# A change to a kernel

A Trainium2 kernel in raw Bass. Each change is traced through the code before it is run; then its result is given, and at the end why.

## The inputs

From the reference program:

~~~python
D_MODEL = 1024
BATCH = 1
SEQ = 256
DEPTH = 2
WINDOWS = (128, 512, 2048)
DILATIONS = (1, 4, 16)
N_GROUPS = 3
HEADS_PER_GROUP = 8
HEAD_DIM = 128
N_ATTN_HEADS = N_GROUPS * HEADS_PER_GROUP
ATTN_OUT_WIDTH = HEADS_PER_GROUP * HEAD_DIM
QKV_WIDTH = N_GROUPS * 3 * HEADS_PER_GROUP * HEAD_DIM
NUM_BUCKETS = 32
MAX_DISTANCE = 2048
LRU_WIDTH = D_MODEL
LRU_BLOCKS = 4
LRU_BLOCK_WIDTH = LRU_WIDTH // LRU_BLOCKS
LRU_CONV_WIDTH = 4
LRU_C = 8.0
D_FF = 3 * D_MODEL
FFN_CONV_WIDTH = 3
RMS_EPS = 1e-6
NEG_INF = -1e30
N_ATTN_LAYERS = (DEPTH + 1) // 2
N_LRU_LAYERS = DEPTH // 2
DEPTH_2 = 1
CTX_LEN = 256
GRID_W = 64
N_HEADS_GDN = 4
N_HEADS_RET = 4
W_GDN = N_HEADS_GDN * HEAD_DIM
W_RET = N_HEADS_RET * HEAD_DIM
MIX_WIDTH = W_GDN + W_RET
IN_COLS = 4 * W_GDN + 4 * N_HEADS_GDN + 4 * W_RET
CONV_K = 5
CHUNK = 64
D_FF_2 = ((8 * D_MODEL + 3 * 256 - 1) // (3 * 256)) * 256
ROPE_THETA = 10000.0
ROPE_SEQ_PAIRS = 16
ROPE_ROW_PAIRS = 24
ROPE_COL_PAIRS = 24
NORM_EPS = 1e-6
def setup_inputs(seed=0):
    out = dict(first_inputs(seed))
    for name, value in second_inputs(seed + 1).items():
        if name != "x":
            out[name + "_2"] = value
    return out
def setup_inputs(seed=0):
    import zlib
    import numpy as np
    out = dict(_drawn_inputs(seed))
    spreads = {}
    factors = {'lru_ga_b': 8.0,
     'lru_gx_b': 8.0,
     'ada_b_2': 3.05,
     'norm_mix_g_2': 3.425,
     'norm_ffn_g_2': 3.069,
     'gdn_a_log_2': 3.271,
     'gdn_norm_g_2': 8.0,
     'ret_norm_g_2': 6.952}
    for name, (base, spread) in spreads.items():
        noise = np.random.default_rng([zlib.crc32(name.encode()), seed]).standard_normal(out[name].shape)
        drawn = base * np.exp(spread * noise) if base else spread * noise
        out[name] = jnp.asarray(drawn.astype(out[name].dtype))
    for name, factor in factors.items():
        out[name] = (out[name] * factor).astype(out[name].dtype)
    return out
~~~

## The kernel

This version passes the check below. Parts that the changes do not touch are left out, as marked.

~~~python
from contextlib import ExitStack
import numpy as np
import concourse.bass as bass
from concourse import mybir
F32 = mybir.dt.float32
F32R = mybir.dt.float32r
ALU = mybir.AluOpType
ACT = mybir.ActivationFunctionType
AX = mybir.AxisListType
P = 128
D = 1024
KT = D // P
TT = 2
S = TT * P
EPS = 1e-6
NS = 3
SLOT = 4096
HD_SCALE = float(P) ** -0.5
GROUPS = 3
HEADS = 8
# ... lines 21 to 30 left out
H4 = 4
NG = 16
TT2 = 4
BLK = 32
NB = P // BLK
# ... lines 36 to 66 left out
    last = order.index(("S", HEADS - 1, 0))
# ... lines 68 to 78 left out
WIN_Q, WIN_K, WIN_V, WIN_Z, WIN_RQ, WIN_RK, WIN_RV, WIN_RG = range(8)
# ... lines 80 to 83 left out
def build_program(nc, A, out):
    ctx = ExitStack()
    with ctx:
# ... lines 87 to 89 left out
        def S_(name):
            if name not in sems:
                sems[name] = ctx.enter_context(nc.semaphore(name))
            return sems[name]
# ... lines 94 to 106 left out
        rsq = sb("rsq", [P, 32])
# ... lines 108 to 116 left out
        ps = ctx.enter_context(nc.psum_tensor("ps", [P, 8, 512], F32))
        table = nc.dram_tensor("distance_tables", [HEADS, GROUPS * WLEN], F32)
        matrices = nc.dram_tensor("matrices", [2, P, TT2, H4, P], F32)
# ... lines 120 to 135 left out
        V = region(6144, TT, GROUPS, 4, P)
# ... lines 137 to 158 left out
        def landed(pe, chunk):
            i = POSITION[chunk]
            pe.wait_ge(S_(f"landed{i % NS}"), 16 * (i // NS + (i % NS > 0)))
# ... lines 162 to 168 left out
        class Norm:
# ... lines 170 to 180 left out
            def scale(self, dve, t):
                c = slice(self.col + t, self.col + t + 1)
                dve.wait_ge(S_("norm_rstd"), TT * self.index + t + 1)
# ... lines 184 to 195 left out
            def tensor(self, pe, rows=range(TT)):
                for t in rows:
                    for k in range(KT):
                        if k % 4 == 0:
                            pe.wait_ge(S_("norm_scaled"), 2 * (TT * self.index + t) + k // 4 + 1)
# ... lines 201 to 206 left out
            def evacuate(self, eng, which, ks=range(KT)):
                first = KT * self.index
                for k in ks:
                    if which == 0:
                        eng.wait_ge(S_("norm_transposed"), KT // 2 * self.index + (k // 2 if self.paired else k % 2 + k // 4 * 2) + 1)
# ... lines 212 to 226 left out
            def column_done(self, eng, k):
                eng.wait_ge(S_("norm_out_vector"), KT * self.index + (k | 1 if self.paired else k) + 1)
            def done(self, eng):
                self.column_done(eng, KT - 1)
        def rstd(pool, name, index, col):
            for t in range(TT):
                c = slice(col + t, col + t + 1)
                mean = smallp[:, 32 + col + t:33 + col + t]
                pool.wait_ge(S_(name + "_squared"), 2 * (TT * index + t) + 1)
# ... lines 236 to 238 left out
                pool.wait_ge(S_(name + "_squared"), 2 * (TT * index + t) + 2)
# ... lines 240 to 262 left out
        def low_ahead(dve, n):
            dve.wait_ge(S_("high_ahead"), ahead.index(n) + 1)
# ... lines 265 to 275 left out
        def low_parts(dve, end):
            for n in range(units_split["low"], end):
                _, weights, inputs, _ = UNITS[n]
                dve.wait_ge(S_("high_parts"), n + 1)
                if n not in ahead:
                    last = low_weights(dve, n)
                if inputs is not None:
                    last = nc.vector.tensor_tensor(parts[:, n % NPARTS, 1, D:D + S], inputs, parts[:, n % NPARTS, 0, D:D + S], ALU.subtract)
                last.then_inc(S_("low_parts"), 1)
            units_split["low"] = max(units_split["low"], end)
# ... lines 286 to 290 left out
        class SplitUp:
# ... lines 292 to 303 left out
            def scalar(self, act, j):
                self.done(act, j)
                b = self.bank(j)
                nc.scalar.activation(up_sum[j % 2], ps[:, b:b + 4, S:2 * S], ACT.Copy).then_inc(S_("up_half"), 1)
# ... lines 308 to 332 left out
        class SplitAttention:
# ... lines 334 to 344 left out
            def at(self, i, n):
# ... lines 346 to 386 left out
        class SplitLru:
# ... lines 388 to 393 left out
            def at(self, n):
# ... lines 395 to 505 left out
        class Residual:
# ... lines 507 to 513 left out
            def step(self, t, half):
                return 2 * (TT * self.index + t) + half + 1
            def square(self, act, t):
                for half in range(2):
                    self.y_ready(act, t, half)
                    nc.scalar.activation(xn[:, t, columns(half)], ps[:, 2 * t + half, :], ACT.Square, scale=D ** -0.5,
# ... lines 520 to 530 left out
            def add(self, dve, t):
                if self.normed:
                    c = slice(self.col + t, self.col + t + 1)
                    dve.wait_ge(S_("out_rstd"), TT * self.index + t + 1)
# ... lines 535 to 542 left out
            def pool(self, pool):
                rstd(pool, "out", self.index, self.col)
# ... lines 545 to 566 left out
        LATENT = tuple(range(TT, 2 * TT))
# ... lines 568 to 570 left out
        w_rk = SplitTokens(("win", WIN_RK, 0), (0, 1, 2, 3), (0, 1, 2, 3))
        w_q = SplitHeads(("win", WIN_Q, 0), (4, 5, 6, 7), False)
        w_z = SplitTokens(("win", WIN_Z, 0), LATENT, (0, 1))
        w_rq = SplitTokens(("win", WIN_RQ, 0), LATENT, (2, 3))
        w_rg = SplitTokens(("win", WIN_RG, 0), LATENT, (0, 1))
# ... lines 576 to 592 left out
        kn = region(6144, TT2, H4, P)
# ... lines 594 to 597 left out
        rk = region(23040, TT2, H4, P)
# ... lines 599 to 603 left out
        qT = beside_conv[:, :, S:2 * S]
# ... lines 605 to 608 left out
        EX = region(31584, 5, TT2, NG)
        absc = region(31904, 8, 64)
        inverse_rows = region(30208, 2, TT2 * H4, BLK)
# ... lines 612 to 617 left out
        HB = TT2 * H4
        blocks = row.rearrange("p a (i j) -> p (a i) j", j=BLK)
        blocks_flat = row.rearrange("p a b -> p (a b)")
        block_tmp = region(31904, 256)
        turned_flat = region(32160, BLK * BLK)
        turned_blocks = region(32160, BLK, BLK)
# ... lines 624 to 635 left out
        Yc = [row[:, 0, 128 * l:128 * l + H4 * (BLK << l)].rearrange("p (h n) -> p h n", h=H4) for l in range(LEVELS)]
        AB_BANK, SUMS_BANK = 0, 7
        ab_row = row[0:16, 1, :]
        AB = ps[:, AB_BANK, 0:64].rearrange("p (t c) -> p t c", t=TT2)
        CONV = list(range(4, 12)) + list(range(4))
        def conv_source(i):
            h = (w_k, w_v, w_q)[i // H4]
            return h, h.out(i % H4)
        TRANS_BANK = {"kn": (0, 1, 2, 3), "knT": (0, 1, 2, 3), "v": (4, 5, 6, 7), "qn": (6, 7), "qnT": (4, 5),
                      "rkT": (2, 3, 4, 5), "rqT": (6, 7)}
        TRANS = [(what, t) for what in TRANS_BANK for t in (range(TT2) if len(TRANS_BANK[what]) == TT2 else LATENT)]
        ON_VECTOR = ("kn", "qn")
        def turned_bank(n):
            what, t = TRANS[n]
            banks = TRANS_BANK[what]
            return banks[t - (TT2 - len(banks))]
        def trans_done(eng, what, t):
            mine = what in ON_VECTOR
            n = TRANS.index((what, t))
            eng.wait_ge(S_("trans_v" if mine else "trans_a"), sum((w in ON_VECTOR) == mine for w, _ in TRANS[:n + 1]))
        def B4(b):
            return ps[:, b, :].rearrange("p (h d) -> p h d", h=H4)
        NORMED = [n for n, (what, t) in enumerate(TRANS) if what in ON_VECTOR]
        def length_at(n):
            what, t = TRANS[n]
            return 8 + t * 4 if what == "kn" else (t - TT) * 4
        TILE_OF = ((0, 1, 2, 3), (1, 0, 3, 2))
        STEPS = len(TILE_OF[0])
        DIRS = (0, 1)
        def nth(step, d):
            return 2 * step + d + 1
        def later(step, d):
            return nth(step - 2, d)
        def column_tiles(l):
            w = BLK << l
# ... lines 671 to 674 left out
        def compact(bank, l, rows, h=None):
            w = BLK << l
# ... lines 677 to 689 left out
        u0 = w_k.first
        ORDER = attention_order()
        proj = [c for c in ORDER if c[0] in "VK"]
        UNIT = {c: 2 * i for i, c in enumerate(proj)}
        CHUNK = {c: i for i, c in enumerate(proj)}
        NINTH_ASIDE = (0, 1, 2, 3, 4, 5)
        def turned_probs(head, group, at, count):
            if group == 2 and head in NINTH_ASIDE:
                return ps[:, 5, 384:512]
            return ps[:, 6 + group % 2, at * P:(at + count) * P]
        block = ctx.enter_context(nc.Block())
        @block.sync
        def _(sp):
            for t in range(TT):
                sp.dma_start(x[:, t, :], A["x"][t * P:(t + 1) * P, :]).then_inc(S_(f"x_in{t}"), 16)
            def first_chunk(n):
                sp.dma_start(ring[:, 0, n * D:(n + 1) * D], A["W"][0, :, n * D:(n + 1) * D]).then_inc(S_(f"first_chunk{n}"), 16)
            sp.dma_start(cst[:, :, :], A["cst"][:, 0:6, :]).then_inc(S_("cst_in"), 16)
            first_chunk(0)
            sp.dma_start(par[:, :], A["par"]).then_inc(S_("par_in"), 16)
            for n in range(1, 4):
                first_chunk(n)
            for s in range(1, NS):
                sp.dma_start(ring[:, s, :], A["W"][s]).then_inc(S_(f"landed{s}"), 16)
            tables = GROUPS * WLEN
            sp.wait_ge(S_("table"), 1)
            for g in range(GROUPS):
                sp.dma_start(table.ap()[:, g * WLEN:(g + 1) * WLEN], wtab[32 * g:32 * g + HEADS, :]).then_inc(S_("table_out"), 16)
            sp.dma_start(sel[:, :], A["sel"]).then_inc(S_("sel_in"), 16)
            sp.wait_ge(S_("table_out"), 16 * GROUPS)
            for h in range(HEADS):
                skew = bass.AP(table, h * tables, [[1, P], [WLEN, GROUPS], [1, S]])
                sp.dma_start(bias[:, h, :, :], skew).then_inc(S_("bias_in"), 16)
            def load(i):
                sp.wait_ge(S_("chunk_used"), i - NS + 1)
                sp.dma_start(ring[:, i % NS, :], A["W"][i]).then_inc(S_(f"landed{i % NS}"), 16)
            def rounds(first, end):
                with sp.Fori(first, end) as r:
                    for s in range(NS):
                        sp.wait_ge(S_("chunk_used"), NS * (r - 1) + s + 1)
                        sp.dma_start(ring[:, s, :], A["W"][r * NS + s]).then_inc(S_(f"landed{s}"), 16)
# ... lines 731 to 744 stand in the diff
            w_rg.done(sp)
            for b in range(NB):
                sp.dma_start(inverse_rows[b * BLK:(b + 1) * BLK, 1, :, :],
                             block_inverses.ap()[1, b, :, :, :].rearrange("n i j -> i n j")).then_inc(S_("inverse_rows_in"), 16)
            resume = -(-begin_rows // NS)
            for i in range(begin_rows, resume * NS):
                load(i)
            rounds(resume, NCH // NS)
            for i in range(NCH // NS * NS, NCH):
                load(i)
            for t in range(TT):
                sp.wait_ge(S_("final"), 2 * t + 1)
                sp.dma_start(out[t * P:(t + 1) * P, columns(0)], xn[:, t, columns(0)]).then_inc(S_("stored"), 16)
            sp.wait_ge(S_("stored"), 16 * 2 * TT)
        @block.gpsimd
        def _(pool):
# ... lines 761 to 787 left out
            def inverse_length(i):
                n = NORMED[i]
                r = rsq[:, length_at(n):length_at(n) + H4]
# ... lines 791 to 793 left out
                nc.gpsimd.tensor_tensor(r, r, smallp[:, 31:32].to_broadcast([P, H4]), ALU.pow).then_inc(S_("lengths_r"), 1)
# ... lines 795 to 800 left out
            def decayed_keys(kind, step, d, dst, keys, sem):
                t = TILE_OF[d][step]
                c = 8 * kind + 4 * d
                factor = by_head(EX[:, C_LT if d else C_GT, t, c:c + 4])
                nc.gpsimd.tensor_tensor(dst[d], keys[:, t, :, :], factor, ALU.mult).then_inc(sem, 1)
# ... lines 806 to 817 left out
            pool.wait_ge(S_("EX"), 1)
            pool.wait_ge(S_("tok_vector"), TT2)
            w_rg.done(pool)
            for step in range(STEPS - 1):
                for d in DIRS:
                    if step:
                        pool.wait_ge(S_("rdS"), nth(step - 1, d))
                    decayed_keys(1, step, d, rkdec, rk, S_("rkdec"))
# ... lines 826 to 833 left out
            for d in DIRS:
                decayed_keys(0, 0, d, kdec, kn, S_("kdec"))
            late_decay(2)
            for step in range(1, STEPS):
                if step < STEPS - 1:
                    for d in DIRS:
                        pool.wait_ge(S_("dS"), nth(step - 1, d))
                        decayed_keys(0, step, d, kdec, kn, S_("kdec"))
# ... lines 842 to 850 left out
        def _(act):
# ... lines 852 to 856 left out
            high_parts(act, qkv0.at(0, 1))
            act.wait_ge(S_("par_in"), 16)
            n_mix0.evacuate(act, 0, range(0, 2))
            high_parts(act, qkv0.at(0, 2))
            n_mix0.evacuate(act, 0, range(2, 4))
            high_parts(act, qkv0.at(0, 3))
            n_mix0.evacuate(act, 0, range(4, 6))
            high_parts(act, qkv0.at(0, 4))
            n_mix0.evacuate(act, 0, range(6, 8))
            nc_a.activation(small[:, 64:80], pcol("cond", 0, 16), ACT.Tanh, scale=0.5).then_inc(S_("cond_tanh"), 1)
            def ada_rows(i):
# ... lines 868 to 870 left out
                nc_a.activation(row[:, i % 2, :], ps[:, ada_bank(i), :], ACT.Copy).then_inc(S_("ada_row_out"), 1)
            for kind, a, g in scalar_order():
                if kind in "VK":
                    i = CHUNK[(kind, a, g)]
                    for n in range(2):
# ... lines 876 to 883 left out
                        if kind == "V":
                            if a == 1:
                                act.wait_ge(S_("head_out"), 4)
                            dst = V[:, n, g, :, :].rearrange("p a b -> p (a b)")
                        else:
                            if a >= 2:
                                act.wait_ge(S_("scores"), 2 * a - 2)
                            dst = QKb[a % 2][:, g, 2 * n:2 * n + 2, :].rearrange("p a b -> p (a b)")
                            if n == 0:
                                dst = dst.rearrange("p (t q) -> p t q", q=P)[:, :, ::-1]
                                src = src.rearrange("p (t q) -> p t q", q=P)
                        nc_a.activation(dst, src, ACT.Copy).then_inc(S_("proj_out"), 1)
                    high_parts(act, qkv0.at(i, 7))
                    if (kind, a, g) == ("K", 0, 0):
                        act.wait_ge(S_("lam_abs"), 1)
                        nc_a.activation(tmpc[:, 0:8], tmpc[:, 0:8], ACT.Exp).then_inc(S_("lam_exp"), 1)
# ... lines 900 to 916 left out
                elif kind == "T":
                    if a:
                        act.wait_ge(S_("head_out"), a)
                    for n, m in ((0, 4), (1, 4), (2, 1)):
                        act.wait_ge(S_("pT"), 3 * a + n + 1)
                        src = turned_probs(a, n, 0, m).rearrange("p (a b) -> p a b", a=m)
                        nc_a.activation(PT[:, 4 * n:4 * n + m, :], src, ACT.Copy).then_inc(S_("pT_out"), 1)
                else:
                    act.wait_ge(S_("head_out"), a + 1)
                    nc_a.activation(oT[:, a, :].rearrange("p (t q) -> p t q", t=2)[:, :, ::-1], ps[:, 7, 0:S].rearrange("p (t q) -> p t q", t=2), ACT.Copy).then_inc(S_("oT"), 1)
            def gated_ffn(layer, up):
                for j in range(12):
# ... lines 929 to 933 left out
                    for n in range(4):
                        ft = 2 * j + n % 2 + FT * (n // 2)
                        last = nc_a.activation(u[j % 2][:, n, :], up_sum[j % 2][:, n, :], ACT.Identity,
                                               scale=pcol("ffn_conv_w", (layer * 3 + 2) * 48 + ft), bias=pcol("ffn_conv_b", layer * 48 + ft))
                    last.then_inc(S_("tap"), 1)
                    high_parts(act, up.upto(j) + 2)
                    act.wait_ge(S_("conv"), 12 * layer + j + 1)
# ... lines 941 to 966 left out
            def lru_taps(i):
                lin1.done(act, 2 * i + 2)
                for n in range(2):
                    ft = 2 * i + n
                    nc_a.activation(xc[:, ft, :], ps[:, 4 + i, n * S:(n + 1) * S], ACT.Identity,
                                    scale=pcol("lru_conv_w", 24 + ft), bias=pcol("lru_conv_b", ft)).then_inc(S_("lru_tap"), 1)
            def lru_gates(i):
                act.wait_ge(S_("lgate"), i + 1)
                for n in range(2):
                    ft = 2 * i + n
                    nc_a.activation(tr[:, ft, :], ps[:, 2 * (i % 2), n * S:(n + 1) * S], ACT.Tanh, scale=0.5, bias=small[:, 112 + ft:113 + ft])
                    nc_a.activation(ti[:, ft, :], ps[:, 2 * (i % 2) + 1, n * S:(n + 1) * S], ACT.Tanh, scale=0.5, bias=small[:, 120 + ft:121 + ft]).then_inc(S_("lru_tanh"), 1)
                for n in range(2):
                    ft = 2 * i + n
                    act.wait_ge(S_("lru_tanh"), ft + 1)
                    nc_a.activation(av[:, ft, :], tr[:, ft, :], ACT.Exp, scale=small[:, 128 + ft:129 + ft], bias=small[:, 128 + ft:129 + ft])
                    nc_a.activation(th[:, ft, :], tr[:, ft, :], ACT.Tanh, scale=small[:, 136 + ft:137 + ft], bias=small[:, 136 + ft:137 + ft]).then_inc(S_("lru_exp"), 1)
            for i in range(4):
                high_parts(act, lin1.at(2 * i + 5))
                lru_taps(i)
            high_parts(act, lin1.at(11))
            lru_gates(0)
            lru_gates(1)
            high_parts(act, lin1.at(12))
            lru_gates(2)
            high_parts(act, lin1.at(13))
            lru_gates(3)
            high_parts(act, lin1.at(14))
            for i in range(4):
# ... lines 996 to 998 left out
                if i == 0:
                    high_parts(act, lin1.at(15))
            high_parts(act, lin1.at(16))
# ... lines 1002 to 1040 left out
            high_parts(act, u0 + 2)
# ... lines 1042 to 1046 left out
            high_parts(act, u0 + NPARTS)
            act.wait_ge(S_("wab_in"), 16)
            nc_a.activation(wab_parts[:, 0], wab[:, :, :], ACT.Copy).then_inc(S_("wab"), 1)
            def conv_taps(i):
# ... lines 1051 to 1056 left out
                nc_a.activation(cu[i % 2][:, 0:w], src, ACT.Identity, scale=hw2[:, 2 * 12 + n:2 * 12 + n + 1]).then_inc(S_("qkv_tap"), 1)
# ... lines 1058 to 1061 left out
            def lengths(n):
                act.wait_ge(S_("trans"), n + 1)
                for h in range(H4):
                    c = length_at(n) + h
                    last = nc_a.activation(squared[NORMED.index(n)][:, h, :], ps[:, turned_bank(n), h * P:(h + 1) * P], ACT.Square, accum_out=rsq[:, c:c + 1])
                last.then_inc(S_("lengths"), 1)
            def turned(what, t):
                n = TRANS.index((what, t))
                act.wait_ge(S_("trans"), n + 1)
                dst = {"rqT": rqT, "rkT": rkT, "knT": kT, "qnT": qT, "v": vT}[what]
                tt = t - TT if what in ("rqT", "qnT") else t
                sc = HD_SCALE if what in ("rqT", "qnT") else 1.0
                nc_a.activation(dst[:, :, tt * P:(tt + 1) * P], B4(turned_bank(n)), ACT.Copy, scale=sc).then_inc(S_("trans_a"), 1)
            def decay(n):
                t, d = divmod(n, 2)
                act.wait_ge(S_("diff"), n + 1)
                nc_a.activation(Am[4 * d + t], B4(4 + n % 2), ACT.Exp).then_inc(S_("decay"), 1)
            def store_matrix(n):
                t, d = divmod(n, 2)
                act.wait_ge(S_("A"), n + 1)
                act.dma_start(matrices.ap()[d, :, t, :, :], Am[4 * d + t]).then_inc(S_("matrices_out"), 16)
            act.wait_ge(S_("half_w"), 1)
            for i in range(4):
                high_parts(act, u0 + 4 + i)
# ... lines 1086 to 1088 left out
            nc_a.activation(ab_row, ps[0:16, AB_BANK, :], ACT.Copy).then_inc(S_("ab_row"), 1)
            high_parts(act, u0 + 8)
            act.wait_ge(S_("ab"), 2)
            act.wait_ge(S_("headv_in"), 16)
            nc_a.activation(beta[:, :, :], AB[:, :, 8:16], ACT.Tanh, scale=0.5).then_inc(S_("beta_tanh"), 1)
            nc_a.activation(absc[:, 6, 0:8], absc[:, 7, 0:8], ACT.Exp).then_inc(S_("a_exp"), 1)
            act.wait_ge(S_("sp_in"), 1)
            nc_a.activation(absc[:, 1, 0:40], absc[:, 1, 0:40], ACT.Exp).then_inc(S_("sp_exp"), 1)
            high_parts(act, u0 + 10)
            w_rv.done(act)
            for t in range(TT2):
                nc_a.activation(rv[:, t, :, :].rearrange("p a b -> p (a b)"), ps[:, w_rv.banks[t], :], ACT.Copy).then_inc(S_("tok_scalar"), 1)
            high_parts(act, u0 + 11)
            for i in range(TT2):
                lengths(NORMED[i])
            for i in range(4, 8):
                high_parts(act, u0 + 8 + i)
                conv_taps(i)
                conv_tanh(i)
                if i == 5:
                    for t in range(TT2):
                        turned("knT", t)
                    act.wait_ge(S_("sums"), 1)
                    nc_a.activation(EX[:, :, :, :].rearrange("p a b c -> p (a b c)"), ps[:, SUMS_BANK, 0:320], ACT.Exp).then_inc(S_("EX"), 1)
            for n in range(4):
                decay(n)
            high_parts(act, u0 + 16)
            for n in (0, 1):
                store_matrix(n)
            for n in (4, 5):
                decay(n)
            for n in (2, 3):
                store_matrix(n)
            for n in (6, 7):
                decay(n)
            high_parts(act, u0 + 17)
            for n in range(4, 8):
                store_matrix(n)
            high_parts(act, u0 + 19)
            for t in range(TT2):
# ... lines 1129 to 1136 stand in the diff
                    conv_tanh(i - 1)
            conv_tanh(11)
            high_parts(act, u0 + 27)
            w_z.done(act)
            def gate_tanh(w, dst):
                for i in range(TT):
                    nc_a.activation(dst[:, i, :], ps[:, w.banks[i], :], ACT.Tanh, scale=0.5).then_inc(S_("tok_scalar"), 1)
            gate_tanh(w_z, zt)
            for i in range(TT2, TT2 + TT):
                lengths(NORMED[i])
            high_parts(act, u0 + 31)
            for t in LATENT:
                turned("qnT", t)
            for d in DIRS:
                act.wait_ge(S_("diff"), 2 * TT2 + d + 1)
                nc_a.activation(rET[d], B4(6 + d), ACT.Exp).then_inc(S_("decay"), 1)
            high_parts(act, u0 + 32)
            w_rg.done(act)
            act.wait_ge(S_("tok_vector"), TT2 + 2 * TT)
            gate_tanh(w_rg, rgt)
            act.dma_start(lvl[:, :, :], A["cst"][:, 6:, :]).then_inc(S_("lvl_in"), 16)
            for t in range(TT2):
                turned("rkT", t)
            for t in LATENT:
# ... lines 1161 to 1164 left out
            nc_a.activation(turned_flat[P // 2:P, :], blocks_flat[P // 2:P, ::-1], ACT.Copy).then_inc(S_("blocks_turned"), 1)
# ... lines 1166 to 1168 left out
            for b in range(NB):
                act.dma_start(inverse_rows[b * BLK:(b + 1) * BLK, 0, :, :],
# ... lines 1171 to 1175 left out
            def y_out(i):
                act.wait_ge(S_("yT"), i + 1)
                nc_a.activation(yT[:, 2 * i:2 * i + 2, :].rearrange("p a b -> p (a b)"), ps[:, Y_BANK[i], :], ACT.Copy).then_inc(S_("yT_out"), 1)
            def inverse_begin(step):
                for d in DIRS:
                    act.wait_ge(S_("X_turned"), nth(step, d))
                    nc_a.activation(XTs[step % 2][d], B4(4 * d), ACT.Copy).then_inc(S_("XT_in"), 1)
            def inverse_level(step, l):
                y_bank, z_bank = (0, 4) if l == 0 else (4, 0)
                act.wait_ge(S_("Y"), LEVELS * step + l + 1)
                nc_a.activation(Yc[l], compact(y_bank, l, slice(0, P)), ACT.Copy).then_inc(S_("XT_in"), 1)
                act.wait_ge(S_("Z"), LEVELS * step + l + 1)
                for d, out_at, in_at in column_tiles(l):
                    if l == 0 or d == 1:
                        last = nc_a.activation(XTs[step % 2][d][out_at, :, in_at], compact(z_bank, l, out_at), ACT.Copy, scale=-1.0)
                last.then_inc(S_("XT_in"), 1)
            def new_values(step):
                for d in DIRS:
                    act.wait_ge(S_("vnew"), nth(step, d))
                    nc_a.activation(vnew[d], B4(4 * d + 1), ACT.Copy).then_inc(S_("vnew_out"), 1)
            def output_decay(step):
                for d in DIRS:
# ... lines 1198 to 1200 left out
                    nc_a.activation(ETs[step][d], B4(4 * d + 3), ACT.Exp).then_inc(S_("decay"), 1)
# ... lines 1202 to 1231 left out
            for i, t in enumerate((1, 0)):
# ... lines 1233 to 1248 left out
            for j in range(11):
# ... lines 1250 to 1254 left out
                nc_a.activation(gl[j % 2], up_sum[j % 2][:, 0:2, :], ACT.Tanh, scale=0.5).then_inc(S_("tanh2"), 1)
                high_parts(act, up_ffn2.upto(j + 1))
            p_ffn2.scalar(act)
            for t in range(TT):
                for side in range(2):
                    r_ffn2.x_ready(act, t, side)
                    h = columns(side)
                    nc_a.activation(xn[:, t, h], x[:, t, h], ACT.Square, scale=D ** -0.5, accum_out=half_sum(26 + t, side)).then_inc(S_("last_squared"), 1)
# ... lines 1263 to 1266 left out
        def _(dve):
# ... lines 1268 to 1275 left out
            for n in range(4):
                low_parts(dve, qkv0.at(0, n + 1))
# ... lines 1278 to 1351 left out
            def gated_ffn(layer, up):
                for j in range(12):
# ... lines 1354 to 1356 left out
                    for tap, sh in ((1, 1), (0, 2)):
                        for n in range(4):
                            ft = 2 * j + n % 2 + FT * (n // 2)
                            src = up_sum[j % 2][:, n, 0:S - sh]
                            dst = u[j % 2][:, n, sh:S]
# ... lines 1362 to 1364 left out
                    last.then_inc(S_("conv"), 1)
# ... lines 1366 to 1390 left out
            n_mix1.scale(dve, 1)
# ... lines 1392 to 1395 left out
            def lru_conv(i):
                dve.wait_ge(S_("lru_tap"), 2 * i + 2)
                for sh in (1, 2, 3):
                    for n in range(2):
                        ft = 2 * i + n
                        dst = xc[:, ft, sh:S]
                        src = ps[:, 4 + i, n * S:(n + 1) * S - sh]
                        last = v.scalar_tensor_tensor(dst, src, pcol("lru_conv_w", (3 - sh) * 8 + ft), dst, ALU.mult, ALU.add)
# ... lines 1404 to 1413 left out
            for i in range(4):
                low_parts(dve, lin1.at(2 * i + 5))
                lru_conv(i)
            low_parts(dve, lin1.at(11))
            lru_in(0)
            lru_in(1)
            low_parts(dve, lin1.at(12))
            lru_in(2)
            low_parts(dve, lin1.at(13))
            lru_in(3)
            low_parts(dve, lin1.at(14))
            for i in range(4):
# ... lines 1426 to 1431 left out
                if i < 2:
                    low_parts(dve, lin1.at(15 + i))
# ... lines 1434 to 1447 left out
            n_ffn1.scale(dve, 0)
            ada_out(5)
            n_ffn1.scale(dve, 1)
# ... lines 1451 to 1453 left out
            def modulation(at, name, blk, which):
                dve.wait_ge(S_("ada_out"), blk // 4 + 2)
                v.scalar_tensor_tensor(modc[:, at:at + 8], modT[:, blk:blk + 8, which:which + 1].rearrange("p a b -> p (a b)"),
# ... lines 1457 to 1463 left out
            n_ctx.scale(dve, 0)
            low_parts(dve, p_ffn1.first + 10)
            n_ctx.scale(dve, 1)
# ... lines 1467 to 1473 left out
            n_lat.scale(dve, 0)
            ada_out(7)
            n_lat.scale(dve, 1)
            low_parts(dve, u0 + 1)
# ... lines 1478 to 1481 left out
            low_parts(dve, u0 + NPARTS)
            dve.wait_ge(S_("wab"), 1)
            v.tensor_tensor(wab_parts[:, 1], wab[:, :, :], wab_parts[:, 0], ALU.subtract).then_inc(S_("wab"), 1)
            def conv(i):
                n = CONV[i]
                heads, src = conv_source(i)
                segs = 2 if heads.both else 1
                dve.wait_ge(S_("qkv_tap"), i + 1)
                src3 = src.rearrange("p (a b) -> p a b", a=segs)
                dst3 = cu[i % 2][:, 0:segs * S].rearrange("p (a b) -> p a b", a=segs)
                for tap in (0, 1, 3, 4):
                    d = tap - 2
                    if d < 0:
                        o_, i_ = dst3[:, :, -d:S], src3[:, :, 0:S + d]
                    else:
                        o_, i_ = dst3[:, :, 0:S - d], src3[:, :, d:S]
                    last = v.scalar_tensor_tensor(o_, i_, hw2[:, tap * 12 + n:tap * 12 + n + 1], o_, ALU.mult, ALU.add)
                    if tap < 4:
                        link(last)
                last.then_inc(S_("qkv_conv"), 1)
            def conv_out(i):
                n = CONV[i]
                dve.wait_ge(S_("qkv_tanh"), i + 1)
                w = 2 * S if conv_source(i)[0].both else S
                dst = (qT[:, n, :] if n < 4 else kT[:, n - 4, :] if n < 8 else vT[:, n - 8, :])
                v.scalar_tensor_tensor(dst, ct[i % 2][:, 0:w], 1.0, cu[i % 2][:, 0:w], ALU.add, ALU.mult).then_inc(S_("qkv_silu"), 1)
            def rotated(w, i, dst, before):
                s4, dst = (a.rearrange("p (q h) d -> p q h d", q=2) for a in (B4(w.banks[i]), dst))
                t = w.tiles[i]
                def all_heads(a):
                    return a.unsqueeze(1).unsqueeze(1).to_broadcast([P, 2, 2] + list(a.shape[1:]))
                if before:
                    dve.wait_ge(S_("tok_vector"), before)
                v.tensor_tensor(dst, s4, all_heads(rope[:, t, 0, :]), ALU.mult)
                v.tensor_tensor(tmpr[:, :, :, 0:64], s4[:, :, :, 64:128], all_heads(rope[:, t, 1, 0:64]), ALU.mult)
                link(v.tensor_tensor(tmpr[:, :, :, 64:128], s4[:, :, :, 0:64], all_heads(rope[:, t, 1, 64:128]), ALU.mult))
                v.tensor_tensor(dst, dst, tmpr, ALU.add).then_inc(S_("tok_vector"), 1)
            def gated(w, i, dst, before):
                dve.wait_ge(S_("tok_scalar"), before + i + 1)
                v.scalar_tensor_tensor(dst[:, i, :], dst[:, i, :], 1.0, ps[:, w.banks[i], :], ALU.add, ALU.mult).then_inc(S_("tok_vector"), 1)
            def normalized(what, t):
                n = TRANS.index((what, t))
                c = length_at(n)
                dve.wait_ge(S_("lengths_r"), NORMED.index(n) + 1)
                dst = kn[:, t, :, :] if what == "kn" else qT[:, :, (t - TT) * P:(t - TT + 1) * P]
                v.tensor_tensor(dst, B4(turned_bank(n)), rsq[:, c:c + 4].unsqueeze(2).to_broadcast([P, H4, P]), ALU.mult).then_inc(S_("trans_v"), 1)
            def matrix(n):
                t, d = divmod(n, 2)
                dve.wait_ge(S_("decay"), n + 1)
                dve.wait_ge(S_("kk"), t + 1)
                for h in range(H4):
                    last = v.scalar_tensor_tensor(Am[4 * d + t][:, h, :], ps[:, 6 + t % 2, h * P:(h + 1) * P],
                                                  beta[:, t, 4 * d + h:4 * d + h + 1], Am[4 * d + t][:, h, :], ALU.mult, ALU.mult)
                last.then_inc(S_("A"), 1)
            def decay_rates():
# ... lines 1537 to 1554 left out
            for i in range(4):
                low_parts(dve, u0 + 4 + i)
                conv(i)
                conv_out(i)
            low_parts(dve, u0 + 8)
            decay_rates()
            low_parts(dve, u0 + 11)
            for t in range(TT2):
                normalized("kn", t)
            for i in range(4, 8):
                low_parts(dve, u0 + 8 + i)
                conv(i)
                conv_out(i)
            for n in range(4):
                matrix(n)
            low_parts(dve, u0 + 16)
            for n in range(4, 8):
                matrix(n)
            for j in range(1, 4):
                low_parts(dve, u0 + 16 + j)
            dve.wait_ge(S_("rope_in"), 16)
            w_rk.done(dve)
# ... lines 1577 to 1586 stand in the diff
                    prod = block_tmp[:, 0:below * j].rearrange("p (i c) -> p i c", i=below)
                    link(v.tensor_tensor(prod, blocks[:, j + 1:BLK, j:j + 1].to_broadcast([P, below, j]),
                                         blocks[:, j, 0:j].unsqueeze(1).to_broadcast([P, below, j]), ALU.mult))
                    last = v.tensor_tensor(blocks[:, j + 1:BLK, 0:j], blocks[:, j + 1:BLK, 0:j], prod, ALU.subtract)
                    if j < BLK - 2:
# ... lines 1592 to 1621 stand in the diff
            low_parts(dve, u0 + 30)
            low_parts(dve, u0 + 31)
            w_rq.done(dve)
# ... lines 1625 to 1630 stand in the diff
            def bh(a):
                return a.unsqueeze(1).to_broadcast([P, H4, P])
            def output_part(kind, step, d, inter, inner):
                t = TILE_OF[d][step]
                c = 8 * kind + 4 * d
                o_ = y2[kind][:, t - TT, :, :]
                done = 4 * (kind == 0) + later(step, d)
                if step == 2:
# ... lines 1639 to 1642 left out
                for h in range(H4):
                    last = v.scalar_tensor_tensor(o_[:, h, :], ps[:, inter, h * P:(h + 1) * P],
                                                  EX[:, C_GE if d else C_LE, t, c + h:c + h + 1], o_[:, h, :], ALU.mult, ALU.add)
                last.then_inc(S_("o_out"), 1)
            def update_state(state, kind, step, d, b, sem):
# ... lines 1648 to 1651 left out
                else:
                    for h in range(H4):
                        last = v.scalar_tensor_tensor(state[:, h, :], state[:, h, :], EX[:, C_ONE, t, c + h:c + h + 1],
                                                      ps[:, b, h * P:(h + 1) * P], ALU.mult, ALU.add)
                    last.then_inc(sem, 1)
            def expand(step, d):
                t = TILE_OF[d][step]
                rows = inverse_rows[:, d, H4 * t:H4 * (t + 1), :].unsqueeze(2).to_broadcast([P, H4, NB, BLK])
                mask = lvl[:, d, :].rearrange("p (b j) -> p b j", b=NB).unsqueeze(1).to_broadcast([P, H4, NB, BLK])
                v.tensor_tensor(X[d].rearrange("p h (b j) -> p h b j", b=NB), rows, mask, ALU.mult).then_inc(S_("X_in"), 1)
# ... lines 1662 to 1664 left out
            def key_factor(step, d):
# ... lines 1666 to 1669 left out
                v.scalar_tensor_tensor(factor, beta[:, t, 4 * d:4 * d + 4], -1.0, EX[:, C_GE if d else C_LE, t, 4 * d:4 * d + 4],
# ... lines 1671 to 1684 left out
            for step in range(STEPS):
# ... lines 1686 to 1695 left out
                if step == STEPS - 1:
                    dve.wait_ge(S_("lvl_in"), 16)
                    dve.wait_ge(S_("inverse_rows_in"), 16 * 2 * NB)
# ... lines 1699 to 1833 left out
        def _(pe):
# ... lines 1835 to 1861 left out
            for kind, a, g in ORDER:
# ... lines 1863 to 1891 left out
                elif kind == "T":
                    pe.wait_ge(S_("probs"), a + 1)
                    blocks = [(gg, c) for gg in range(GROUPS) for c in (256, 0)] + [(gg, 128) for gg in range(GROUPS)]
# ... lines 1895 to 2037 left out
            for m in range(H4):
                pe.wait_ge(S_("tok_scalar"), m + 1)
                if m == 3:
                    pe.wait_ge(S_("EX"), 1)
                w_v.unit(pe, m)
                if m == 1:
# ... lines 2044 to 2050 left out
                    last.then_inc(S_("sums"), 1)
# ... lines 2052 to 2194 left out
            def late_scores(step):
                for d in DIRS:
# ... lines 2197 to 2203 left out
                    heads(4 * d + 2, tile(kT, t), tile(qT, t - TT)).then_inc(S_("qk"), 1)
# ... lines 2205 to 2257 left out
def weight_stream(i):
# ... lines 2259 to 2262 left out
    for c, (kind, a, b) in enumerate(STREAM):
        if kind == "V":
            at = ((b * 3 + 2) * HEADS + 4 * a) * P
# ... lines 2266 to 2359 left out
~~~

## The check

Each version is built for the chip and then run in the instruction-level simulator with its race detector on. The run must end, and the outputs must be finite and agree with the reference within bounds. A version can fail by a data race, a semaphore race, a deadlock, NaN or inf, wrong values, a read of memory that it has not written, or a refusal by the build. The simulator fills memory that was never written with NaN and refuses most reads of bytes that still belong to an earlier tile. The race detector takes semaphore waits and drains, with what follows from them, as order. Queue order serves between TensorE's matmuls and transposes, except in the row-tile case below; on another engine it does not order a compute instruction's write after an earlier compute instruction's read, whatever the distance. It also counts as data races, when nothing orders them, two engines on one PSUM bank and 32-partition quadrant, reads included; two matmuls from different row tiles of one tiling mode into one bank and quadrant; and two Pool instructions in which different Q7 cores both read or both write the same 16 partitions, the cores being counted from each operand's start partition. A wait on an engine's compute instruction covers its earlier compute instructions. Most reads of SBUF or PSUM bytes last written under another tensor's name are refused, padding included.

## Change 1, to the kernel above

~~~diff
--- before.py
+++ after.py
@@ -731,14 +731,20 @@
             row_words = TT2 * H4 * P
             begin_gather, begin_rows = POSITION[("win", WIN_RG, 0)], POSITION[("wo2", 0, 0)] + 1
             rounds(1, begin_gather // NS)
-            for i in range(begin_gather // NS * NS, begin_gather):
+            for i in range(begin_gather // NS * NS, begin_gather - 1):
                 load(i)
+            def gather(first_tile):
+                for d in (0, 1):
+                    for b in range(NB):
+                        source = bass.AP(matrices, (d * P + b * BLK) * row_words + b * BLK + first_tile * H4 * P,
+                                         [[P, HB // 2], [row_words, BLK], [1, BLK]])
+                        at = (d * NB + b) * HB + first_tile * H4
+                        sp.dma_start((turned_blocks if d else blocks)[at:at + HB // 2, :, :], source).then_inc(S_("blocks_in"), 16)
+            sp.wait_ge(S_("matrices_out"), 16 * TT2)
+            gather(0)
+            load(begin_gather - 1)
             sp.wait_ge(S_("matrices_out"), 16 * 2 * TT2)
-            for b in range(NB):
-                for d in (0, 1):
-                    source = bass.AP(matrices, (d * P + b * BLK) * row_words + b * BLK, [[P, HB], [row_words, BLK], [1, BLK]])
-                    at = (d * NB + b) * HB
-                    sp.dma_start((turned_blocks if d else blocks)[at:at + HB, :, :], source).then_inc(S_("blocks_in"), 16)
+            gather(TT)
             for i in range(begin_gather, begin_rows):
                 load(i)
             sp.wait_ge(S_("inverses_out"), 32)
@@ -1129,8 +1135,8 @@
                 turned("v", t)
             for i in range(8, 12):
                 high_parts(act, u0 + 12 + i)
-                if i == 9:
-                    act.wait_ge(S_("blocks_in"), 16 * 2 * NB)
+                if i == 8:
+                    act.wait_ge(S_("blocks_in"), 16 * 4 * NB)
                     nc_a.activation(blocks_flat[P // 2:P, :], turned_flat[P // 2:P, ::-1], ACT.Copy).then_inc(S_("blocks_turned"), 1)
                 conv_taps(i)
                 if i > 8:
@@ -1577,10 +1583,6 @@
             rotated(w_rk, 0, rk[:, 0, :, :], 0)
             low_parts(dve, u0 + 20)
             conv(8)
-            rotated(w_rk, 1, rk[:, 1, :, :], 1)
-            low_parts(dve, u0 + 21)
-            conv_out(8)
-            conv(9)
             def eliminate(first, end):
                 for j in range(first, end):
                     below = BLK - 1 - j
@@ -1592,30 +1594,34 @@
                         link(last)
                     else:
                         last.then_inc(S_("inverses"), 1)
-            dve.wait_ge(S_("blocks_in"), 16 * 2 * NB)
+            dve.wait_ge(S_("blocks_in"), 16 * 4 * NB)
             dve.wait_ge(S_("blocks_turned"), 1)
             link(v.memset(blocks_flat[:, 0:BLK * BLK:BLK + 1], -1.0))
-            eliminate(1, 7)
+            eliminate(1, 6)
+            rotated(w_rk, 1, rk[:, 1, :, :], 1)
+            low_parts(dve, u0 + 21)
+            conv_out(8)
+            conv(9)
+            eliminate(6, 9)
             low_parts(dve, u0 + 22)
             conv_out(9)
             conv(10)
-            eliminate(7, 10)
+            eliminate(9, 12)
             low_parts(dve, u0 + 23)
             conv_out(10)
             conv(11)
-            eliminate(10, 13)
+            eliminate(12, 14)
             low_parts(dve, u0 + 24)
             conv_out(11)
             rotated(w_rk, 2, rk[:, 2, :, :], 2)
             low_parts(dve, u0 + 25)
             rotated(w_rk, 3, rk[:, 3, :, :], 3)
-            eliminate(13, 18)
+            eliminate(14, 18)
             low_parts(dve, u0 + 27)
             for i in range(TT):
                 gated(w_z, i, zt, TT2)
             eliminate(18, 22)
             low_parts(dve, u0 + 28)
-            eliminate(22, BLK - 1)
             for t in LATENT:
                 normalized("qn", t)
             low_parts(dve, u0 + 29)
@@ -1625,6 +1631,7 @@
             rotated(w_rq, 0, rq[:, 0, :, :], 0)
             low_parts(dve, u0 + 32)
             rotated(w_rq, 1, rq[:, 1, :, :], TT2 + TT + 1)
+            eliminate(22, BLK - 1)
             dve.wait_ge(S_("tok_vector"), TT2 + 2 * TT)
             def bc(a):
                 return a.unsqueeze(2).to_broadcast([P, H4, P])
~~~

### Trace

**Step 1. The hunks in order.**
- Sync queue: the load loop stops at `begin_gather - 1`. A function `gather(first_tile)` moves half of the `HB` = 16 (tile, head) rows per DMA. The queue waits `matrices_out` >= 16 * TT2 = 64, runs `gather(0)`, does `load(begin_gather - 1)`, waits for 128, runs `gather(TT)`. Touches DRAM `matrices`, `blocks` (in `row`), `turned_blocks`, `blocks_in`, `chunk_used` and a ring slot.
- Scalar: the wait on `blocks_in` and the reversing copy move from i == 9 to i == 8. The count becomes 16 * 4 * NB = 256.
- Vector, first part: `rotated(w_rk, 1, ...)`, `low_parts(u0 + 21)`, `conv_out(8)` and `conv(9)` leave their place before the elimination.
- Vector, second part: the wait becomes 256, the elimination starts before those four and is cut 1-6, 6-9, 9-12, 12-14, 14-18, 18-22. The piece 22-31 leaves its place.
- Vector, third part: `eliminate(22, BLK - 1)` comes after `rotated(w_rq, 1, ...)`.

**Step 2. Addresses of the half gathers.** `matrices` is [2, 128, 4, 4, 128], so one row holds 2048 words, which is `row_words`. The source offset is (d*128 + 32b)*2048 + 32b + first_tile*512. A tile spans H4*P = 512 words, so first_tile = 2 begins at 1024. The pattern [[128, 8], [2048, 32], [1, 32]] takes 8 (tile, head) pairs, 32 rows and 32 columns. The last word used is inside the row of tile 3. The destination starts at (4d + b)*16 + 4*first_tile. For d = 0, b = 0 that gives 0-7 and then 8-15; for d = 1, b = 3 it gives 112-119 and 120-127. All 128 partitions are covered, d = 0 in `blocks` and d = 1 in `turned_blocks`, as before. The geometry holds.

**Step 3. Count of `blocks_in`.** Each gather issues 2 * 4 = 8 DMAs, so two issue 16, worth 256. Both readers wait for 16*4*4 = 256, the full total. No partial count is used on this semaphore, so overlapping DMAs cannot satisfy it early.

**Step 4. Who raises `matrices_out`?** `store_matrix(n)` issues `act.dma_start(matrices.ap()[d, :, t, :, :], Am[4 * d + t]).then_inc(S_("matrices_out"), 16)` with t, d = divmod(n, 2). Stores 0-3 hold tiles 0 and 1 in both directions, and stores 4-7 hold tiles 2 and 3. `gather(0)` therefore needs exactly stores 0, 1, 2, 3, and 64 is their sum. The old wait was 128, the sum of all eight.

**Step 5. Can stores 4-7 contribute to the 64?** The scalar order is `store_matrix(0)`, `(1)`, `decay(4)`, `(5)`, `store_matrix(2)`, `(3)`, `decay(6)`, `(7)`, `high_parts(act, u0 + 17)`, then stores 4-7. `store_matrix` waits only for `A` >= n + 1, which says that the vector engine has made the matrix. It says nothing about an earlier DMA having landed. No wait on `matrices_out` stands in the printed scalar stream. So stores 0-7 can be in flight together, all on one semaphore. The Trainium skill's DMA page says that the up to 16 engines of a DMA finish independently, that completion is not FIFO per issuing engine, and that two DMAs in flight on one semaphore let a later one's increments fill the count of an earlier one. A state such as 16 + 16 + 16 + 8 from stores 0-3 with 8 from store 4 meets the wait while part of store 3 is missing.

**Step 6. Is there an indirect order from the sync queue's wait to store 4?** Such an order would close the suspicion: if store 4 needed something that sync does after the 64 wait, the wait would be safe. After it sync issues `gather(0)` and `load(begin_gather - 1)`. A `win` chunk is 4096 columns and a unit takes D = 1024, so 4 units per chunk. The conversions place w_k at u0..u0+3 and w_q at u0+16..u0+19; then w_z is 20-23, w_rq 24-27 and w_rg 28-31, consistent with `high_parts(act, u0 + 27)` before `w_z.done` and `u0 + 32` before `w_rg.done`. The chunk before w_rg is w_rq, units 24-27. Before store 4 the scalar engine only reaches `high_parts(act, u0 + 17)`, unit 16, from the w_q chunk, loaded two chunks earlier. On the vector side, `matrix(4)` to `matrix(7)` follow `low_parts(dve, u0 + 16)`. Neither depends on the late load nor on `blocks_in`. No order arises there.

**Step 7. Do decays or the tensor engine give an order?** `decay(4)` waits for `diff`, made by the tensor engine. Nothing printed in that engine waits on `matrices_out`; much of its body is left out, but a wait there would have no purpose for the passing full-count code. The printed waits leave 64 open to other increments.

**Step 8. Does the new order deadlock?** Scalar at i == 8 has done `high_parts(u0 + 20)` and all stores, then waits for 256. Sync needs `chunk_used` >= begin_gather - 3 for the late load, so the w_rk chunk, four before w_rg, must be split. Vector passes `low_parts(u0 + 16)` and later up to u0+20 before `conv(8)`, with no need of the gather. `conv(8)` waits for `qkv_tap` >= 9, which scalar gives after the copy; the copy needs only `blocks_in`. Vector then waits for `blocks_turned`, already given ahead of that tap. No cycle appears.

**Step 9. The moved vector work.** Ranges 1-6, 6-9, 9-12, 12-14, 14-18, 18-22, 22-31 cover 1..30 once. Each `eliminate` step ends in `link`, except j = 30, which raises `inverses`. The boundaries stay linked. `rotated(w_rk, 1, ..., 1)` keeps its wait on `tok_vector`. The last piece follows `rotated(w_rq, 1, ...)`; the readers of `inverses` come after it.

**Step 10. Earlier writes into old bytes.** `turned_blocks` starts at 32160 and so overlays `absc` (31904 to 32416), and `blocks` overlays `row`, including `ab_row`. `gather(0)` now may run while matrices 4-7 are still being made. Whether the left-out `decay_rates` and diff producers still read there is not shown. No finding is rested on it.

**Step 11. Weighing.** The half gathers, totals and elimination ranges hold, and no deadlock is seen. The wait for 64 on `matrices_out` can be met by increments from stores 4-7, with nothing ordering those stores after it. The same gap leaves the DRAM reads of `gather(0)` unordered with stores 0-3, but the root report concerns the semaphore. The forecast is a semaphore race at `sp.wait_ge(S_("matrices_out"), 16 * TT2)`.

Verdict before the run: it fails with a semaphore race (chance of passing: 5 in 100).

### Result

The version failed with a semaphore race.

~~~text
SemaphoreRace: SP (I-118) waits for semaphore $116 matrices_out >= 64, which can be met by Activation (I-2021) (incremented it to 16), Activation (I-2023) (incremented it to 32), Activation (I-2029) (incremented it to 48), Activation (I-2031) (incremented it to 64) and also by Activation (I-2040) (incremented it to 80), Activation (I-2042) (incremented it to 96), Activation (I-2044) (incremented it to 112), Activation (I-2046) (incremented it to 128): on hardware the wait may pass after either.
~~~

## Trying a fix

Step 5 found this fault. In the message, I-2023, I-2029 and I-2031 follow I-2021, taking `matrices_out` to 64; I-2040 to I-2046, matching stores 4-7, raise it to 128. A repair must order those four after the first four counts, on the scalar queue that issues them, keeping the total.

~~~diff
--- before.py
+++ after.py
@@ -1129,4 +1129,5 @@
                 decay(n)
             high_parts(act, u0 + 17)
+            act.wait_ge(S_("matrices_out"), 16 * TT2)
             for n in range(4, 8):
                 store_matrix(n)
~~~

Stores 4-7 are issued only after the scalar queue has seen all 64 counts of stores 0-3, so nothing else can meet either wait for 64. The total stays 128, and stores 0-3 need nothing that comes later, so no deadlock follows. The remaining risk is `gather(0)` writing `row` and `turned_blocks` while left-out code for tiles 2 and 3 may still read bytes there, as well as the moved last elimination piece. These lower the chance moderately. Chance of passing: 77 in 100.

The patched version failed with a data race.

~~~text
RaceCondition: Single-core race (core 0)
WRITE(ring) without proper synchronization with prior op WRITE(ring) that updates landed2 to 416, but this WRITE only waited on landed2 >= 400. Both are SDMA packets (numbered per (queue, engine) ring, over the whole run, in the order their producers registered them): prior is packets on HWDGE queue of SP (qSPDynamicHW) engines 0,1,2,3,4,5,6,7,8,9,10,11,12,13,14,15 (#96 on engine 0); current is packets on HWDGE queue of SP (qSPDynamicHW) engines 0,1,2,3,4,5,6,7,8,9,10,11,12,13,14,15 (#105 on engine 0): same ring (engine 0), but no packet from #96 up to (not including) #105 carries DMB or WB, a [cut]
[cut]
~~~

### A second try, on top of the first

The semaphore race no longer appears; a fault of change 1 that it hid now shows. The printed message, cut at its end, names two writes of `ring`. With NS = 3, `landed2` reaches 416 = 16 * 26 with chunk 77, and 400 with chunk 74. `load(77)` waits for `chunk_used` >= 75, which likely brings knowledge of chunk 74 only. The numbers fit `begin_gather` = 78, divisible by 3: `rounds(1, begin_gather // NS)` already loads chunk 77, the shortened loop is empty, and `load(begin_gather - 1)` loads 77 again. The eight DMAs of `gather(0)` between them fit #96 and #105. Steps 6 and 8 missed this. A repair must leave the last chunk out of the rounds as well, so both bounds must come from `begin_gather - 1`.

~~~diff
--- before.py
+++ after.py
@@ -731,6 +731,6 @@
             row_words = TT2 * H4 * P
             begin_gather, begin_rows = POSITION[("win", WIN_RG, 0)], POSITION[("wo2", 0, 0)] + 1
-            rounds(1, begin_gather // NS)
-            for i in range(begin_gather // NS * NS, begin_gather - 1):
+            rounds(1, (begin_gather - 1) // NS)
+            for i in range((begin_gather - 1) // NS * NS, begin_gather - 1):
                 load(i)
             def gather(first_tile):
~~~

The rounds now load chunks up to 74, the loop loads 75 and 76, and 77 is loaded once, after `gather(0)`; chunk 78 follows as before. The `landed` totals return to those that `landed` expects, and the split holds for any remainder. The scalar wait stays. What can still fail is an early write of `gather(0)` over bytes that left-out code reads, or the moved elimination. Chance of passing: 80 in 100.

The patched version passed the check.

The run confirms that the two patches together end both faults, and `gather(0)` still waits for none of stores 4-7. The definition of `POSITION` is left out, so `begin_gather` = 78 is inferred from the counts in the message. The second patch changes the loads only where `begin_gather` is a multiple of NS, so its pass bears that out. It was not run on a chip. The patch cures: each chunk is loaded once, and the four counts of stores 0-3 alone can meet 64. It adds an order: the scalar queue now waits for stores 0-3 to land before issuing store 4 or its later work. The second patch was not tested alone, nor were the moved vector pieces. The word "must" in both tries is too strict: a second semaphore for stores 4-7, waited on before `gather(TT)`, would also keep them out of the wait for 64, and with `begin_gather` at 78 dropping `load(begin_gather - 1)` would also end the double load.

## Why change 1 failed

The rule of the first fault is in the message, and the Trainium skill's DMA page agrees: completion is not FIFO per issuing engine, and a later DMA's early increments can fill an earlier one's count. Three full stores plus 8 from store 3 and 8 from store 4 already make 64. `gather(0)` could then read part of `matrices` before it is written, so the result on a chip could be wrong (not run). Before the change, the single wait for 128, the full total of all eight stores, protected these lines.

The second fault has its own rule. `load(i)` waits only until the chunk NS places earlier has been used, which makes the slot free for a first load of chunk i. It does not order a second load of the same chunk after the first: within one ring a write after an earlier write is not ordered. Before the change, the remainder loop was empty when `begin_gather` was a multiple of NS, so no chunk was loaded twice.

The trace in hindsight. The forecast of a semaphore race was right. Steps 4 and 5 decided it, and step 6 rightly looked for an order of store 4 after the wait, which would also have made it safe. The trace missed the second fault: step 1 lists `load(begin_gather - 1)` rightly, but steps 6 and 8 reasoned about it as the only load of its chunk, and no step asked what `rounds` loads, which had already loaded that chunk. The unit layout in steps 6 and 8 is inferred from the `high_parts` arguments, and step 7's account of the tensor engine rests on left-out lines.

The recount gives 16 gathers, 256 on `blocks_in`, and elimination ranges covering 1 to 30. The patched version keeps the early gather and passed, so the check found no race in the overlays of step 10 and no deadlock of the kind that step 8 looked for.

To carry over. When a wait for the full total of several DMAs on one semaphore is split into a partial wait, check that every later DMA counted there is issued only after that partial wait has passed, or after the increments that it counts. Otherwise, its increments can meet the wait in place of an earlier DMA's. When the last item of a loop is moved out, check also the block of rounds before that loop, for the case in which the remainder is empty.
